# A change to a kernel

A Trainium2 kernel in Tile. Each change is traced through the code before it is run; then its result is given, and at the end why.

## The inputs

From the reference program:

~~~python
D_MODEL = 1024
BATCH = 1
SEQ = 256
DEPTH = 1
CONV_WIDTH = 512
CONV_KERNEL = 31
N_HEADS = 8
QK_NOPE_DIM = 64
QK_ROPE_DIM = 32
V_HEAD_DIM = 64
Q_LORA_RANK = 384
KV_LORA_RANK = 256
ROPE_THETA = 10000.0
Q_BLOCK = 128
QK_HEAD_DIM = QK_NOPE_DIM + QK_ROPE_DIM
MLA_WIDTH = N_HEADS * V_HEAD_DIM
D_FF = 2816
FFN_KERNEL = 3
N_BRANCHES = 2
NORM_EPS = 1e-6
IN_SPLITS = (2 * CONV_WIDTH, Q_LORA_RANK, KV_LORA_RANK, QK_ROPE_DIM, N_BRANCHES * D_MODEL)
D_IN = 2 * CONV_WIDTH + Q_LORA_RANK + KV_LORA_RANK + QK_ROPE_DIM + N_BRANCHES * D_MODEL
DEPTH_2 = 2
CHUNK = 64
RMS_EPS = 1e-6
POOL_WINDOWS = (2, 4, 8, 16)
N_POOL_GROUPS = len(POOL_WINDOWS)
POOL_WIDTH = D_MODEL // 2
POOL_GROUP = POOL_WIDTH // N_POOL_GROUPS
CONV_CH = D_MODEL // 2
CONV_K = 3
MIX_IN0 = POOL_WIDTH + 3 * CONV_CH
HEAD_DIM = 64
N_Q_HEADS = D_MODEL // HEAD_DIM
N_KV_HEADS = 2
Q_PER_KV = N_Q_HEADS // N_KV_HEADS
WINDOW = 128
WINDOW_CHUNKS = -(-WINDOW // CHUNK)
N_BUCKETS = 32
MAX_DISTANCE = 128
def setup_inputs(seed=0):
    out = dict(first_inputs(seed))
    for name, value in second_inputs(seed + 1).items():
        if name != "x":
            out[name + "_2"] = value
    return out
def setup_inputs(seed=0):
    import zlib
    import numpy as np
    out = dict(_drawn_inputs(seed))
    spreads = {}
    factors = {'conv_ln_b': 2.702,
     'q_norm_g': 8.0,
     'kv_norm_g': 3.246,
     'ev_norm_ffn_2': 3.09,
     'od_norm_mix_2': 3.952,
     'od_sinks_2': 64.0,
     'od_b_o_2': 10.242,
     'od_norm_ffn_2': 2.67,
     'final_norm_2': 23.222,
     'od_b_qkv_2': 3.76}
    for name, (base, spread) in spreads.items():
        noise = np.random.default_rng([zlib.crc32(name.encode()), seed]).standard_normal(out[name].shape)
        drawn = base * np.exp(spread * noise) if base else spread * noise
        out[name] = __import__('jax').numpy.asarray(drawn.astype(out[name].dtype))
    for name, factor in factors.items():
        out[name] = (out[name] * factor).astype(out[name].dtype)
    return out
~~~

## The kernel

This version passes the check below. Parts that the changes do not touch are left out, as marked.

~~~python
import math
from collections import deque
from contextlib import ExitStack
import numpy as np
import concourse.bass as bass
import concourse.bacc as bacc
import concourse.tile as tile
from concourse import mybir
from concourse.bass_utils import run_bass_kernel_spmd
F32 = mybir.dt.float32
F32R = mybir.dt.float32r
I32 = mybir.dt.int32
AF = mybir.ActivationFunctionType
ALU = mybir.AluOpType
AX = mybir.AxisListType
PSUM = bass.MemoryType.PSUM
T = 256
D = 1024
KD = 8
FF = 2816
KF = 22
FE = 3584
NE = 8
H1 = 8
EPS = 1e-6
BAND = 384
TWO_PI = 6.283185307179586
C1 = 6.28125
C2 = 0.0019350051879882812
C3 = TWO_PI - C1 - C2
NCAP = 128
EARLY = 0
MANUAL = False
N_MORE = 5
LEAD0 = 8
LEAD1 = 13
N_HALF = 5
AHEAD = 3
NBG = 5
PG = 8
HASTE = 300
CONV_FIRST = 15
BRIEF = {"hl", "bias", "xqh", "xql", "K", "Q", "gate", "V", "P", "cy", "csq"}
PLAIN = {("conv_in", 0), ("conv_in", 1)} | {("gates", i) for i in range(PG)}
N_MM = 5
N_RAW = 6
N_PAIR = 26
def _tiles(w, cols, k0=0, kn=None):
    kt = w.shape[0] // 128
    kn = kt if kn is None else kn
    v = w.reshape(kt, 128, w.shape[1])[k0:k0 + kn][:, :, cols]
    return np.ascontiguousarray(v.transpose(1, 0, 2)).reshape(128, -1)
def _span(a, n):
    return np.arange(a, a + n)
def _perm_heads():
    return np.concatenate([np.concatenate([_span(64 * i, 64), _span(64 * (8 + i), 64)]) for i in range(8)])
def _dense_chunks():
    out = []
    def full(name, tag, k, starts, n=256):
        for s in starts:
            out.append((name, tag, _span(s, n), 0, k))
    for a in (0, 512, 256, 768):
        full("w_in", "conv_in", 8, [a])
    kr = 1664
    swap = np.concatenate([_span(kr + 16, 16), _span(kr, 16)])
    rope = np.concatenate([_span(kr - 64, 64), _span(kr, 32), swap])
    qkv = np.concatenate([_span(1024, 640), rope])
    for i in range(3):
        out.append(("w_in", "lat", qkv[256 * i:256 * i + 256], 0, 8))
    full("w_in", "gates", 8, [1696 + 256 * i for i in range(EARLY)])
    for half in range(2):
        cols = []
        for h in range(4 * half, 4 * half + 4):
            b = 96 * h
            cols += [_span(b, 96), _span(b + 80, 16), _span(b + 64, 16)]
        out.append(("w_uq", "uq", np.concatenate(cols), 0, 3))
    kn = np.concatenate([_span(128 * h, 64) for h in range(8)])
    vn = kn + 64
    out.append(("w_ukv", "ukv", np.concatenate([kn, vn]), 0, 2))
    full("w_in", "gates", 8, [1696 + 256 * i for i in range(EARLY, 8)])
    full("w_conv_out", "conv_out", 4, [0, 512], 512)
    full("w_mla_out", "mla_out", 4, [0, 512], 512)
    full("w_out", "out1", 8, [0, 256, 512, 768])
    for i in range(11):
        full("w_ffn_up", "ffn1", 8, [256 * i, FF + 256 * i])
    def down(name, tag):
        for c in range(4):
            for k0, kn in ((0, 8), (8, 8), (16, 6)):
                out.append((name, tag, _span(256 * c, 256), k0, kn))
    down("w_ffn_down", "down1")
    full("ev_w_in_2", "ev_in", 8, [0, 256, 1024, 1536, 1280, 1792, 512, 768])
# ... lines 92 to 95 left out
    down("ev_ffn_down_2", "down2")
    out.append(("od_w_qkv_2", "kv", _span(1024, 256), 0, 8))
    q = _perm_heads()
    for i in range(4):
        out.append(("od_w_qkv_2", "q", q[256 * i:256 * i + 256], 0, 8))
    full("od_w_o_2", "od_out", 8, [0, 256, 512, 768])
    return out
CHUNKS = _dense_chunks()
SIZES = [len(c[2]) * c[4] for c in CHUNKS]
STARTS = np.concatenate([[0], np.cumsum(SIZES)]).astype(np.int64) * 128
_VECS = [
# ... lines 107 to 112 left out
POFF = {}
NP = 0
# ... lines 115 to 117 left out
def _vec(a):
    a = np.asarray(a)
    a = a.reshape(-1, a.shape[-1])
    r, c = a.shape
    return np.ascontiguousarray(a.reshape(r, c // 128, 128).transpose(2, 1, 0)).reshape(128, -1)
def _trig_columns():
    inv = (1.0 / (np.float32(10000.0) ** (np.arange(0, 32, 2, dtype=np.float32) / np.float32(32)))).astype(np.float32)
    p = np.arange(128)
    freq = inv[p % 16]
    turn = np.where(p < 96, 0.25, np.where(p < 112, 0.5, 0.0)).astype(np.float32)
    phase = (turn.astype(np.float64) * TWO_PI).astype(np.float32)
    return np.stack([freq, turn, phase], 1).astype(np.float32)
def _counts():
    t = np.arange(16, dtype=np.float32) + 1
    rows = [np.float32(1.0) / np.minimum(t, np.float32(w)) for w in (2, 4, 8, 16)]
    return np.broadcast_to(np.concatenate(rows).astype(np.float32), (128, 64))
def _buckets():
    nb, ex = 16, 8
    rel = np.arange(BAND) - 255
    n = np.abs(rel)
    nf = np.maximum(n, 1).astype(np.float32)
    large = ex + (np.log(nf / np.float32(ex)) / np.float32(math.log(128 / ex)) * np.float32(nb - ex)).astype(np.int32)
    large = np.minimum(large, nb - 1)
    b = np.where(rel > 0, nb, 0) + np.where(n < ex, n, large)
    return (np.arange(32)[:, None] == b[None, :]).astype(np.float32)
def _at(j, part):
    if part == 4:
        return 6 * j + 8 if j < 6 else 40
    return part + (6 * j - 2 if j else 0)
def _square_consts():
    i = np.eye(128, dtype=np.float32)
    u = np.triu(np.ones((128, 128), np.float32), 1)
    j = np.broadcast_to(np.arange(128, dtype=np.float32), (128, 128))
    return np.concatenate([i, u, j], 1)
def _layout(a):
# ... lines 153 to 157 left out
    for (name, _, cols, k0, kn), s, z in zip(CHUNKS, STARTS, SIZES):
# ... lines 159 to 176 left out
    for n, (s, c) in POFF.items():
        pv[:, s:s + c] = g[n] if n in ("trig", "count") else _vec(g[n])
    return {
        "x_t": np.ascontiguousarray(g["x"][0].reshape(T, 8, 128).transpose(2, 1, 0)).reshape(128, 2048),
# ... lines 181 to 184 left out
        "sinks": g["od_sinks_2"].reshape(1, 16),
        "final": g["final_norm_2"].reshape(1, D),
    }
class Stream:
    def __init__(self, k, srcs, plain):
        self.k, self.srcs, self.plain, self.wide, self.lead = k, srcs, plain, None, LEAD0
        self.loaded = self.split = self.used = 0
        self.halves = [(i, q) for i, (_, n) in enumerate(srcs) for q in range(1 if i in plain else -(-n // 1024))]
        self.raw, self.parts = {}, {}
    def load(self, upto):
        nc = self.k.nc
        while self.loaded < min(upto, len(self.srcs)):
            i = self.loaded
            ap, n = self.srcs[i]
            more = self.wide is not None and (i - self.wide) % (N_RAW + N_MORE) < N_MORE
            t = (self.k.more if more else self.k.raw).tile([128, 2048], F32, name="raw")
            nc.sync.dma_start(t[:, :n], ap)
            self.raw[i] = t
            self.loaded += 1
    def halve(self):
# ... lines 205 to 213 left out
        hi = self.k.whi.tile([128, 1024], F32R, name="whi")
        lo = self.k.wlo.tile([128, 1024], F32R, name="wlo")
        v = t[:, 1024 * q:1024 * q + n]
        nc.scalar.activation(hi[:, :n], v, AF.Copy)
        nc.vector.tensor_sub(lo[:, :n], v, hi[:, :n].bitcast(F32))
        self.parts.setdefault(i, []).append((hi, lo, n))
    def next(self, kn, held=0):
        i = self.used
        self.load(i + self.lead)
        while self.split < len(self.halves) and (self.halves[self.split][0] <= i or self.ahead(i) < min(AHEAD, N_HALF - 2 - held)):
            self.halve()
        self.used += 1
        cols = self.srcs[i][1] // kn
        out = []
        for hi, lo, n in self.parts.pop(i):
            out += [(hi[:, c:c + cols], lo if lo is None else lo[:, c:c + cols]) for c in range(0, n, cols)]
        return out
    def ahead(self, i):
        return sum(len(v) for j, v in self.parts.items() if j > i)
class Act:
    def __init__(self, tiles):
        self.p = tiles
    def __getitem__(self, i):
        return self.p[i // 2][:, i % 2]
class Body:
    def __init__(self, tc, ctx, aps, dbg=None, stop=None):
        self.tc, self.nc, self.ctx, self.a, self.dbg_aps, self.stop = tc, tc.nc, ctx, aps, dbg or {}, stop
        self.bg = deque()
    def dbg(self, name, act, n=128):
        if name in self.dbg_aps:
            for i, t in enumerate(act.p):
                t = t if t.dtype == F32 else t.bitcast(F32)
                self.nc.gpsimd.dma_start(self.dbg_aps[name][:n, 2 * i:2 * i + 2], t[:n])
    def par(self, name, i=0, n=1):
        s, _ = POFF[name]
        return self.vecs[:, s + i:s + i + n]
    def pair(self, name, dt=F32, shape=(128, 2, 256)):
        return (self.bp if name in BRIEF and self.bp else self.pp).tile(list(shape), dt, name=name, tag="pair")
    def act(self, name, n, dt=F32):
        return Act([self.pair(name, dt) for _ in range(n // 2)])
    def parts(self, name, n=8):
        return self.act(name + "h", n, F32R), self.act(name + "l", n, F32R)
    def row(self, name, shape=(128, 256), dt=F32):
        return self.rp.tile(list(shape), dt, name=name, tag="row")
    def small(self, name, n):
        return self.sm.tile([128, n], F32, name=name, tag=f"s{n}")
    def bank(self, shape=(128, 2, 256), name="mm", bufs=N_MM):
        return self.ps.tile(list(shape), F32, name=name, bufs=bufs)
    def aux(self, shape=(128, 2, 256)):
        return self.bank(shape, "aux", 8 - N_MM)
    def run_bg(self, n=1):
        for _ in range(n):
            while self.bg:
                g = self.bg[0]
                if next(g, "end") == "end":
                    self.bg.popleft()
                    continue
                self.bg.rotate(-1)
                break
    def drain_bg(self):
        while self.bg:
            self.run_bg()
    def mm(self, out, a, b, start, stop):
        self.nc.tensor.matmul(out, a, b, start=start, stop=stop, skip_group_check=True)
    def next(self, kn, held=0):
        self.w = self.st.next(kn, held)
    def mm3(self, ps, kn, nf, x, k0=0, first=True, last=True, c0=0):
        for k, (hi, lo) in enumerate(self.w):
            xh, xl = (None, None) if lo is None else (x[0][k0 + k], x[1][k0 + k])
            for f in range(nf):
                cs = slice(c0 + 128 * f, c0 + 128 * f + 128)
                if lo is None:
                    self.mm(ps[:, f], hi[:, cs], x[2][k0 + k], first and k == 0 and f == 0, last and k == kn - 1)
                    continue
                self.mm(ps[:, f], hi[:, cs], xh, first and k == 0 and f == 0, False)
                self.mm(ps[:, f], hi[:, cs], xl, False, False)
                self.mm(ps[:, f], lo[:, cs], xh, False, last and k == kn - 1)
    def dense(self, x, kn=8, c0=0, new=True, k0=0):
        if new:
            self.next(kn)
        ps = self.bank()
        self.mm3(ps, kn, 2, x, k0, c0=c0)
        return ps
    def halve(self, h, l, src, scale=None):
        nc = self.nc
        if scale is None:
            nc.scalar.activation(h, src, AF.Copy)
            nc.vector.tensor_sub(l, src, h.bitcast(F32))
        else:
            nc.scalar.activation(h, src, AF.Identity, scale=scale)
            nc.vector.scalar_tensor_tensor(l, src, scale, h.bitcast(F32), op0=ALU.mult, op1=ALU.subtract)
    def halve_scaled(self, dst, j, src, name):
        for f in range(2):
            self.halve(dst[0][2 * j + f], dst[1][2 * j + f], src[:, f], self.par(name, 2 * j + f))
    def stat(self):
        return {"acc": self.pair("acc"), "n": 0}
    def stat_add(self, s, v):
        nc = self.nc
        if s["n"] == 0:
            nc.scalar.activation(s["acc"], v, AF.Square)
        else:
            sq = self.pair("sq")
            nc.scalar.activation(sq, v, AF.Square)
            nc.vector.tensor_add(s["acc"], s["acc"], sq)
        s["n"] += 1
    def total(self, tiles):
        ps = self.aux()
        for i, t in enumerate(tiles):
            self.mm(ps[:, 0], self.ones, t, i == 0, i == len(tiles) - 1)
        return ps[:, 0]
    def inv_rms(self, name, ps, n):
        r = self.row(name)
        self.nc.scalar.activation(r, ps, AF.Sqrt, scale=1.0 / n, bias=self.eps)
        self.nc.vector.reciprocal(r, r)
        return r
    def stat_rms(self, name, s, n=D):
        return self.inv_rms(name, self.total([s["acc"][:, 0], s["acc"][:, 1]]), n)
    def both(self, t):
        return t[:, None, :].to_broadcast([128, 2, 256])
    def body(self):
        tc, nc, ctx, a = self.tc, self.nc, self.ctx, self.a
        self.n_raw = N_RAW
        pool = lambda n, b, **kw: ctx.enter_context(tc.tile_pool(name=n, bufs=b, **kw))
        self.cp = pool("cp", 1)
        self.raw, self.whi, self.wlo = pool("rawp", self.n_raw), pool("whip", N_HALF), pool("wlop", N_HALF)
        self.sm, self.rp, self.pp = pool("sm", 8), pool("rp", 8), pool("pp", N_PAIR)
        self.brief = ExitStack()
        self.bp = self.brief.enter_context(tc.tile_pool(name="bp", bufs=4 * N_MORE))
        self.ps = pool("psp", 1, space=PSUM)
        self.dram = pool("dramp", 1, space=bass.MemoryType.DRAM)
        if MANUAL:
            ctx.enter_context(tc.manual_schedule())
        else:
            ctx.enter_context(tc.manual_schedule(engines={mybir.EngineType.SP}))
        wd, we = a["w_dense"], a["w_exp"]
        srcs = [(bass.AP(tensor=wd.tensor, offset=wd.offset + int(s), ap=[[z, 128], [1, z]]), z)
# ... lines 350 to 354 left out
        self.vecs = self.cp.tile([128, NP], F32, name="vecs")
# ... lines 356 to 358 left out
        self.sq = self.cp.tile([128, 384], F32, name="squares")
        nc.gpsimd.dma_start(self.sq, a["squares"])
        self.ident, self.upper, self.iota = (self.sq[:, 128 * i:128 * i + 128] for i in range(3))
        self.ones = self.cp.tile([128, 128], F32, name="ones")
        nc.vector.memset(self.ones, 1.0)
        self.eps = self.cp.tile([128, 1], F32, name="eps")
        nc.vector.memset(self.eps, EPS)
        self.st.load(3)
        self.identr = self.cp.tile([128, 128], F32R, name="identr")
# ... lines 368 to 405 left out
    def block1(self):
        nc = self.nc
        u = self.cp.tile([128, 4, 286], F32, name="wide")
# ... lines 409 to 411 left out
        for i in range(2):
            x = self.xn if i else self.xg
            val, gate, z = self.dense(x), self.dense(x), self.pair("z")
            y = u[:, 2 * i:2 * i + 2, 15:271]
            if i == 0:
                nc.vector.tensor_mul(y, val, self.both(self.rstd))
                nc.vector.tensor_mul(z, gate, self.both(self.rstd))
                val, gate = y, z
            nc.scalar.activation(z, gate, AF.Sigmoid)
            nc.vector.tensor_mul(y, val, z)
        lat = self.act("lat", 6)
        kr, t = self.pair("kr"), self.pair("krt")
        for i in range(3):
            p = self.dense(self.xn)
            if i < 2:
                nc.scalar.activation(lat.p[i], p, AF.Copy)
            else:
                nc.scalar.activation(lat[4], p[:, 0], AF.Copy)
                nc.vector.tensor_mul(t[64:96, 0], p[64:96, 1], self.tg[64:96])
                nc.vector.tensor_mul(t[64:96, 1], p[96:, 1], self.tg[96:])
            self.run_bg(2)
        self.K, self.Q = self.act("K", 8), self.act("Q", 8)
# ... lines 434 to 437 left out
        for name, a, b, n in (("q", 0, 3, 384), ("kv", 3, 5, 256)):
# ... lines 439 to 442 left out
            for k in range(a, b):
                nc.vector.scalar_tensor_tensor(lat[k], lat[k], self.par(name + "_norm_g", k - a), r,
                                               op0=ALU.mult, op1=ALU.mult)
                self.halve(lp[0][k], lp[1][k], lat[k])
        gates = self.act("gate", 16)
        self.gate_i = 0
        def gate():
            p = self.dense(self.xn)
            nc.scalar.activation(gates.p[self.gate_i], p, AF.Copy)
            self.gate_i += 1
            self.run_bg(NBG)
        for _ in range(EARLY):
            gate()
        cb = self.both(self.tg)
        for half in range(2):
# ... lines 458 to 472 left out
        V = []
        for b in range(2):
            p = self.bank((128, 512))
            ts = slice(128 * b, 128 * b + 128)
            for k in range(2):
# ... lines 478 to 481 left out
                self.mm(p, kh, lo, False, k == 1)
            V.append(self.pair("V", shape=(128, 512)))
            nc.scalar.activation(V[b], p, AF.Copy)
        self.dbg("Q", self.Q, 96)
# ... lines 486 to 488 left out
        for _ in range(CONV_FIRST):
            next(conv)
        self.bg.append(conv)
        self.bg.append(self.mla(V, o))
        for _ in range(EARLY, 8):
            gate()
        self.drain_bg()
        self.dbg("ch", self.conv[0])
        with self.tc.issue_after(self.last_exp.ins):
            for g in gates.p:
                nc.scalar.activation(g, g, AF.Sigmoid)
# ... lines 500 to 514 left out
        self.dbg("x1", self.x)
    def project(self, y, gname, bias=None):
        s, xn = self.stat(), self.parts("xn")
        for j in range(4):
            self.residual(j, self.dense(y), s, xn, gname, bias)
        self.rstd, self.xn = self.stat_rms("rstd", s), xn
    def residual(self, j, ps, s, xn, gname, bias=None):
        nc = self.nc
        x = self.x.p[j]
        if bias is None:
            nc.vector.tensor_add(x, ps, x)
        else:
            for f in range(2):
                nc.vector.scalar_tensor_tensor(x[:, f], ps[:, f], self.par(bias, 2 * j + f), x[:, f],
                                               op0=ALU.add, op1=ALU.add)
        self.stat_add(s, x)
        if xn is not None:
            self.halve_scaled(xn, j, x, gname)
    def conv31(self, u):
        nc = self.nc
        y = self.act("cy", 4)
        n = 0
        for c in range(4):
# ... lines 538 to 547 left out
        for p in y.p:
            nc.vector.tensor_sub(p, p, self.both(mu))
        sq = self.act("csq", 4)
        for p, q in zip(y.p, sq.p):
            nc.scalar.activation(q, p, AF.Square)
# ... lines 553 to 558 left out
        for c in range(4):
            nc.scalar.activation(y[c], y[c], AF.Silu, scale=self.par("conv_ln_g", c), bias=self.par("conv_ln_b", c))
        yield
        for i in range(2):
            self.halve(self.conv[0].p[i], self.conv[1].p[i], y.p[i])
    def mla(self, V, o):
        nc = self.nc
        scale = 96.0 ** -0.5
        P, PT = {}, {}
        po = None
        def scores(h):
# ... lines 570 to 576 left out
            for q in range(2):
                self.last_exp = nc.scalar.activation(p[:, q], ps[:, q], AF.Exp, bias=mx[:, q:q + 1], scale=scale,
                                                     accum_out=mx[:, 2 + q:3 + q])
            nc.vector.reciprocal(mx[:, 2:], mx[:, 2:])
# ... lines 581 to 583 left out
        def turn(h):
            ps = self.aux()
            for k in range(2):
                for q in range(2):
                    nc.tensor.transpose(ps[:, k, 128 * q:128 * q + 128], P[h][:, q, 128 * k:128 * k + 128], self.ident)
            t = self.pair("PT")
            nc.scalar.activation(t, ps, AF.Copy)
            PT[h] = t
# ... lines 592 to 608 left out
    def ffn_mul(self, g, u):
        h, l = self.pair("hh", F32R), self.pair("hl", F32R)
        self.nc.vector.tensor_mul(g, g, u)
        self.halve(h, l, g)
        self.hid[0].p.append(h)
        self.hid[1].p.append(l)
    def down(self, done):
        for j in range(4):
            ps = self.bank()
            for k0, kn in ((0, 8), (8, 8), (16, 6)):
                self.next(kn)
                self.mm3(ps, kn, 2, self.hid, k0, k0 == 0, k0 == 16)
            done(j, ps)
    def ffn1(self):
# ... lines 623 to 625 left out
        for i in range(11):
            ys = []
            for part in range(2):
# ... lines 629 to 631 left out
                for f in range(2):
                    t = 22 * part + 2 * i + f
                    w = lambda j: self.par("ffn_dw_w", 3 * t + j)
                    nc.scalar.activation(y[:, f], z[:, f], AF.Identity, scale=w(1), bias=self.par("ffn_dw_b", t))
                    nc.vector.scalar_tensor_tensor(y[:, f, 1:], z[:, f, :255], w(0), y[:, f, 1:],
                                                   op0=ALU.mult, op1=ALU.add)
                    nc.vector.scalar_tensor_tensor(y[:, f, :255], z[:, f, 1:], w(2), y[:, f, :255],
                                                   op0=ALU.mult, op1=ALU.add)
                if part == 0:
                    nc.scalar.activation(y, y, AF.Silu)
                ys.append(y)
            self.ffn_mul(ys[0], ys[1])
        s, s2 = self.stat(), self.stat()
        xn, x2 = self.parts("xn"), self.act("x", 8)
        def done(j, ps):
            self.residual(j, ps, s, None, None)
            for f in (2 * j, 2 * j + 1):
                nc.scalar.activation(x2[f], self.x[f], AF.Identity, scale=self.par("norm_f_g", f))
            self.halve_scaled(xn, j, x2.p[j], "ev_norm_mix_2")
            self.stat_add(s2, x2.p[j])
# ... lines 652 to 662 left out
    def even(self):
        nc = self.nc
        rb = self.both(self.rstd)
        pw = self.pair("poolw", shape=(128, 4, 128))
        nc.gpsimd.dma_start(pw, self.a["pool_w"].rearrange("p (g c) -> p g c", g=4))
        u = self.wide
        nc.gpsimd.memset(u[:, :, :16], 0.0)
        ping = [self.cp.tile([128, 272], F32, name=f"ping{i}") for i in range(2)]
# ... lines 671 to 676 left out
        def pool():
            for g in range(4):
                ug = u[:, g, :272]
                for n in range(g + 1):
                    src, d = (ping[(n + 1) % 2] if n else ug), ping[n % 2]
                    nc.vector.tensor_add(d[:, 16:], src[:, 16:], src[:, 16 - (1 << n):272 - (1 << n)])
                yield
# ... lines 684 to 692 left out
                yield
        self.bg.append(pool())
        self.bias_table()
        cs = []
        for i in range(2):
# ... lines 698 to 702 left out
            for f in range(2):
# ... lines 704 to 706 left out
                nc.vector.scalar_tensor_tensor(c[:, f, 2:], z[:, f, :254], w(0), c[:, f, 2:], op0=ALU.mult, op1=ALU.add)
            cs.append(c)
            self.run_bg(2)
        for i in range(2):
            t = self.pair("t")
            nc.vector.tensor_mul(t, self.dense(self.xn), rb)
            nc.vector.tensor_mul(t, t, cs[i])
            self.halve(y[0].p[2 + i], y[1].p[2 + i], t)
            self.run_bg(2)
        self.drain_bg()
        self.dbg("yh", y[0])
        self.project(y, "ev_norm_ffn_2")
        self.dbg("x3", self.x)
    def ffn2(self):
        nc = self.nc
        rb = self.both(self.rstd)
        self.hid = Act([]), Act([])
        for i in range(11):
            g, u = self.pair("y"), self.pair("z")
            nc.vector.tensor_mul(g, self.dense(self.xn), rb)
            nc.scalar.activation(g, g, AF.Silu)
            nc.vector.tensor_mul(u, self.dense(self.xn), rb)
            self.ffn_mul(g, u)
        s, xn = self.stat(), self.parts("xq")
        self.bias_load()
        self.down(lambda j, ps: self.residual(j, ps, s, xn, "od_norm_mix_2"))
        self.rstd, self.xn = self.stat_rms("rstd", s), xn
        self.dbg("x4", self.x)
    def bias_table(self):
        nc = self.nc
        oh, rb = self.pair("buckets", shape=(32, BAND)), self.row("relb", (32, 16))
        nc.gpsimd.dma_start(oh, self.a["buckets"])
        nc.gpsimd.dma_start(rb, self.a["rel_bias"])
        ps = self.aux((128, BAND))
        self.mm(ps[:16], rb, oh, True, True)
        t = self.pair("band", shape=(16, BAND))
        nc.scalar.activation(t, ps[:16], AF.Copy)
        self.skew = self.dram.tile([16, 128 * BAND], F32, name="skew")
        nc.gpsimd.dma_start(self.skew.rearrange("h (q r) -> h q r", q=128),
                            t[:, None, :].to_broadcast([16, 128, BAND]))
    def bias_load(self):
        nc = self.nc
        self.bias = Act([self.pair("bias") for _ in range(8)])
        for i, t in enumerate(self.bias.p):
            src = bass.AP(tensor=self.skew.tensor, offset=self.skew.offset + 2 * i * 128 * BAND + 127,
                          ap=[[BAND - 1, 128], [128 * BAND, 2], [1, 256]])
            nc.gpsimd.dma_start(t, src)
            nc.gpsimd.memset(t[:64, :, 192:], -1e30)
            nc.gpsimd.memset(t[64:, :, :64], -1e30)
    def odd(self):
        nc, ctx = self.nc, self.ctx
        rb = self.both(self.rstd)
        self.sinks = self.small("sinks", 16)
        nc.gpsimd.dma_start(self.sinks, self.a["sinks"].partition_broadcast(128).rearrange("p a t -> p (a t)"))
        gw = self.pair("gw", shape=(128, 8, 8))
        nc.vector.tensor_mul(gw, self.par("od_router_2", 0, 64).rearrange("p (k e) -> p k e", e=NE),
                             self.par("od_norm_ffn_2", 0, 8)[:, :, None].to_broadcast([128, 8, 8]))
        kv, z = self.pair("kv"), self.pair("z")
        nc.vector.tensor_mul(z, self.dense(self.xn), rb)
        for f in range(2):
            nc.scalar.activation(kv[:, f], z[:, f], AF.Identity, bias=self.par("b_kv", f))
        ps = self.aux((128, 2, 128))
        for b in range(2):
            nc.tensor.transpose(ps[:, b], kv[:, 1, 128 * b:128 * b + 128], self.ident)
        V = self.row("V2", (128, 2, 128))
        nc.scalar.activation(V, ps, AF.Copy)
        o = self.parts("o")
        stages = [self.attend(i, kv, V, o) for i in range(8)]
        self.Q = Act([])
        live = []
        def step():
            for g in live[::-1]:
                if next(g, "end") == "end":
                    live.remove(g)
        for j in range(4):
            p, z, q = self.dense(self.xn), self.pair("z"), self.pair("q")
            nc.vector.tensor_mul(z, p, rb)
            for f in range(2):
                nc.scalar.activation(q[:, f], z[:, f], AF.Identity, bias=self.par("b_q", 2 * j + f))
            self.Q.p.append(q)
            for i in (2 * j, 2 * j + 1):
                live.append(stages[i])
                step()
        while live:
            step()
        self.brief.close()
        self.bp = None
        self.more = ctx.enter_context(self.tc.tile_pool(name="more", bufs=N_MORE, reuse_waits="tile"))
        self.st.wide, self.st.lead = self.st.loaded, LEAD1
        s = self.stat()
        self.x0 = [[self.pair("x0", shape=(128, 512)) for _ in range(2)] for _ in range(2)]
        self.xt = [[self.pair("xt", shape=(128, 512)) for _ in range(2)] for _ in range(2)]
        self.low = self.small("low", 8)
        nc.vector.tensor_scalar(self.low, self.iota[:, :NE], -8.0, None, op0=ALU.add)
        lg = self.aux((128, 2, 8))
        self.ex = {}
        for j in range(4):
            ps = self.dense(o)
            with self.tc.high_priority(offset=HASTE):
                x = self.x.p[j]
                for f in range(2):
                    nc.vector.scalar_tensor_tensor(x[:, f], ps[:, f], self.par("od_b_o_2", 2 * j + f), x[:, f],
                                                   op0=ALU.add, op1=ALU.add)
                for f in range(2):
                    for b in range(2):
                        self.mm(lg[:, b], x[:, f, 128 * b:128 * b + 128], gw[:, 2 * j + f], j + f + b == 0, j + f == 4)
                ps = self.aux()
                for f in range(2):
                    for b in range(2):
                        nc.tensor.transpose(ps[:, b, 128 * f:128 * f + 128], x[:, f, 128 * b:128 * b + 128], self.ident)
                if j == 3:
                    place = self.rank(lg)
                cs = slice(256 * (j % 2), 256 * (j % 2) + 256)
                for b in range(2):
                    nc.scalar.activation(self.x0[b][j // 2][:, cs], ps[:, b], AF.Copy)
                if j == 3:
                    place()
                    S = self.slots(0)
                    xe = self.feats(0, S)
        for x in self.x.p:
            self.stat_add(s, x)
        self.dbg("x5", self.x)
        self.weigh(s)
        self.weights(0, S, xe)
    def attend(self, i, kv, V, o):
        nc = self.nc
        s1, s0 = self.pair("s1"), self.row("s0", (128, 2, 128))
        for g in range(2):
            h, r = 8 * g + i, slice(64 * g, 64 * g + 64)
            ps = self.aux((128, BAND))
            self.mm(ps[:, :256], self.Q[i][r, 128:], kv[r, 0], True, True)
            self.mm(ps[:, 256:], self.Q[i][r, :128], kv[r, 0, :128], True, True)
            nc.vector.scalar_tensor_tensor(s1[:, g], ps[:, :256], 0.125, self.bias[h], op0=ALU.mult, op1=ALU.add)
            nc.vector.scalar_tensor_tensor(s0[:, g], ps[:, 256:], 0.125, self.bias[h][:, 128:], op0=ALU.mult, op1=ALU.add)
        m = self.small("m", 16)
        mx, nm, sm, se = (m[:, 4 * n:4 * n + 4].rearrange("p (b g) -> p b g", b=2) for n in range(4))
# ... lines 843 to 848 left out
        for b, s in ((0, s0), (1, s1)):
            for g in range(2):
                nc.scalar.activation(s[:, g], s[:, g], AF.Exp, bias=nm[:, b, g:g + 1], accum_out=sm[:, b, g:g + 1])
        nc.scalar.activation(se, se, AF.Exp)
        nc.vector.tensor_add(sm, sm, se)
# ... lines 854 to 859 left out
        for g in range(2):
            ps = self.aux((128, BAND))
            for n, t in enumerate((s0[:, g], s1[:, g, :128], s1[:, g, 128:])):
                nc.tensor.transpose(ps[:, 128 * n:128 * n + 128], t, self.ident)
            pt.append(self.pair("pt", shape=(128, BAND)))
            nc.scalar.activation(pt[g], ps, AF.Copy)
        yield
# ... lines 867 to 872 left out
    def rank(self, lg):
        nc = self.nc
        sm = lambda n: self.cp.tile([128, 2, NE], F32, name=n)
        l, c, sel = sm("l"), sm("c"), sm("sel")
        oh1, oh2 = self.oh = sm("oh1"), sm("oh2")
        m = self.tops = self.cp.tile([128, 5, 2], F32, name="tops")
        up = lambda t: t[:, :, None].to_broadcast([128, 2, NE])
        io = self.iota[:, None, :NE].to_broadcast([128, 2, NE])
        low = self.low[:, None, :].to_broadcast([128, 2, NE])
        nc.vector.tensor_copy(l, lg)
        def top(oh, mx, at):
            nc.vector.tensor_reduce(mx, l, axis=AX.X, op=ALU.max)
            nc.vector.tensor_tensor(c, l, up(mx), op=ALU.is_equal)
            nc.vector.scalar_tensor_tensor(c, c, -8.0, io, op0=ALU.mult, op1=ALU.add)
            nc.vector.tensor_reduce(at, c, axis=AX.X, op=ALU.min)
            nc.vector.tensor_tensor(oh, low, up(at), op=ALU.is_equal)
        top(oh1, m[:, 0], m[:, 2])
        nc.vector.scalar_tensor_tensor(l, oh1, -3e38, l, op0=ALU.mult, op1=ALU.add)
# ... lines 891 to 897 left out
        def place():
            nc.vector.scalar_tensor_tensor(self.place, pc[:, :2], 1.0, sel, op0=ALU.add, op1=ALU.mult)
            nc.vector.tensor_scalar(self.place, self.place, -1.0, None, op0=ALU.add)
            self.sel = sel
        return place
    def weigh(self, s):
# ... lines 904 to 911 left out
        rs = self.small("rs", 2)
        nc.scalar.activation(rs, ps[:, :, 0], AF.Sqrt, scale=1.0 / D, bias=self.eps)
        nc.vector.reciprocal(rs, rs)
        w1, w2 = m[:, 3], m[:, 4]
# ... lines 916 to 921 left out
        self.scal = self.cp.tile([128, 2, NE, 2], F32, name="scal")
# ... lines 923 to 926 left out
    def slots(self, e):
        S = self.row("S", (128, 2, NCAP))
        for b in range(2):
            self.nc.vector.tensor_scalar(S[:, b], self.iota, self.place[:, b, e:e + 1], None, op0=ALU.is_equal)
        return S
    def weights(self, e, S, xe):
        nc = self.nc
        S_t = self.row("St", (128, T), F32R)
        ps = self.aux((128, 258))
        for b in range(2):
            self.mm(ps[:, 256:], S[:, b], self.scal[:, b, e], b == 0, b == 1)
        for b in range(2):
            nc.tensor.transpose(ps[:, 128 * b:128 * b + 128], S[:, b], self.ident)
        cs = self.small("cs", 2)
        nc.vector.tensor_copy(cs, ps[:, 256:])
        nc.scalar.activation(S_t, ps[:, :256], AF.Copy)
        self.ex[e] = {"St": S_t, "cw": cs[:, 0:1], "rs": cs[:, 1:2], "x": xe}
    def feats(self, e, S):
        xe = [[self.pair("xe" + n, F32R, (128, 4, NCAP)) for _ in range(2)] for n in "hl"]
        for i in range(4):
            ps = self.aux((128, 2, NCAP))
            h, ks = i // 2, (2 * i % 4, 2 * i % 4 + 1)
            for k in ks:
                for b in range(2):
                    self.mm(ps[:, k % 2], self.x0[b][h][:, 128 * k:128 * k + 128], S[:, b], b == 0, b == 1)
            for k in ks:
                self.halve(xe[0][h][:, k], xe[1][h][:, k], ps[:, k % 2], self.par("od_norm_ffn_2", 4 * h + k))
        return xe
    def gather(self, e):
        S = self.slots(e)
        yield
        xe = self.feats(e, S)
        yield
        self.weights(e, S, xe)
    def wide_mm(self, ps, x):
        for h in range(2):
            self.next(4)
            for k, (hi, lo) in enumerate(self.w):
                xh, xl = x[0][h][:, k], x[1][h][:, k]
                self.mm(ps, xh, hi, h + k == 0, False)
                self.mm(ps, xl, hi, False, False)
                self.mm(ps, xh, lo, False, h + k == 4)
    def expert(self, e, before):
        nc = self.nc
        x = self.ex[e]
        out = [self.bank((128, 512)) for _ in range(2)]
        def turn(h):
            ps = self.aux((128, 4, NCAP))
            for k in range(4):
                nc.tensor.transpose(ps[:, k], h[:, 128 * k:128 * k + 128], self.ident)
            t = [self.pair("ht" + n, F32R, (128, 4, NCAP)) for n in "hl"]
            self.halve(t[0], t[1], ps)
            return t
        def down(j, t):
            ws = []
            for n in range(2):
                self.next(2, 2 * n if j == 6 else 0)
                ws += self.w
                if j < 6:
                    for c in range(2):
                        half(j, t, ws, c, (2 * n, 2 * n + 1))
            if j == 6:
                for c in range(2):
                    half(j, t, ws, c, range(4))
        def half(j, t, ws, c, fs):
            cs = slice(512 * c, 512 * c + 512)
            for f in fs:
                hh, hl, (hi, lo) = t[0][:, f], t[1][:, f], ws[f]
                self.mm(out[c], hh, hi[:, cs], j + f == 0, False)
                self.mm(out[c], hl, hi[:, cs], False, False)
                self.mm(out[c], hh, lo[:, cs], False, j == 6 and f == 3)
        h = None
        for j in range(8):
            if j < 7:
                g = self.bank((128, 512))
                self.wide_mm(g, x["x"])
            if j == 0:
                before()
            if h is not None:
                t = turn(h)
            if j < 7:
                u = self.bank((128, 512))
                self.wide_mm(u, x["x"])
                h = self.pair("h", shape=(128, 512))
                nc.scalar.activation(h, g, AF.Silu, scale=x["rs"])
                nc.vector.scalar_tensor_tensor(h, u, x["rs"], h, op0=ALU.mult, op1=ALU.mult)
            if j:
                down(j - 1, t)
            self.run_bg()
        o = []
        for c in range(2):
            o.append([self.pair("o" + n, F32R, (128, 512)) for n in "hl"])
            self.halve(o[c][0], o[c][1], out[c], x["cw"])
        return x["St"], o, e == 0
    def scatter(self, S_t, o, first, after=lambda b, c: None):
        for c in range(2):
            for b in range(2):
                ps = self.aux((128, 512))
                st = S_t[:, 128 * b:128 * b + 128]
                self.mm(ps, st, o[c][0], True, False)
                self.mm(ps, st, o[c][1], False, True)
                self.nc.vector.tensor_add(self.xt[b][c], ps, (self.x0 if first else self.xt)[b][c])
                after(b, c)
    def count(self):
        nc = self.nc
        pc = self.aux((128, NE))
        for b in range(2):
            self.mm(pc, self.ones, self.sel[:, b], b == 0, b == 1)
        most, top = self.small("most", 1), self.cp.tile([128, 1], I32, name="topi")
        nc.vector.tensor_reduce(most, pc, axis=AX.X, op=ALU.max)
        nc.vector.tensor_copy(top, most)
        self.late = self.cp.tile([128, 2, NE], F32, name="late")
        nc.vector.tensor_scalar(self.late, self.place, -float(NCAP), None, op0=ALU.add)
        self.most = nc.values_load(top[0:1, 0:1], min_val=0, max_val=T,
                                   skip_runtime_bounds_check_because="a count of tokens")
    def overflow(self):
        with self.tc.If(self.most > NCAP):
            for e in range(NE):
                self.late_expert(e, self.late)
    def late_expert(self, e, late):
        nc = self.nc
        we = self.a["w_exp"]
        def chunk(i, k):
            t = self.raw.tile([128, 2048], F32, name="raw")
            nc.sync.dma_start(t, we[e, i])
            return t.rearrange("p (k c) -> p k c", k=k)
        S, S_t = self.row("S", (128, 2, NCAP)), self.row("St", (128, T))
        for b in range(2):
            nc.vector.tensor_scalar(S[:, b], self.iota, late[:, b, e:e + 1], None, op0=ALU.is_equal)
        ps = self.aux((128, 258))
        for b in range(2):
            nc.tensor.transpose(ps[:, 128 * b:128 * b + 128], S[:, b], self.ident)
        for b in range(2):
            self.mm(ps[:, 256:], S[:, b], self.scal[:, b, e], b == 0, b == 1)
        nc.scalar.activation(S_t, ps[:, :256], AF.Copy)
        cs = self.small("cs", 2)
        nc.vector.tensor_copy(cs, ps[:, 256:])
        xe = []
        for h in range(2):
            ps = self.aux((128, 4, NCAP))
            xe.append(self.pair("xe", shape=(128, 4, NCAP)))
            for k in range(4):
                for b in range(2):
                    self.mm(ps[:, k], self.x0[b][h][:, 128 * k:128 * k + 128], S[:, b], b == 0, b == 1)
                nc.scalar.activation(xe[h][:, k], ps[:, k], AF.Identity, scale=self.par("od_norm_ffn_2", 4 * h + k))
        out = [self.bank((128, 512)) for _ in range(2)]
        for j in range(7):
            gu = []
            for part in range(2):
                ps = self.bank((128, 512))
                for h in range(2):
                    w = chunk(_at(j, 2 * part) + h, 4)
                    for k in range(4):
                        self.mm(ps, xe[h][:, k], w[:, k], h + k == 0, h + k == 4)
                gu.append(ps)
            t = self.pair("h", shape=(128, 512))
            nc.scalar.activation(t, gu[0], AF.Silu, scale=cs[:, 1:2])
            nc.vector.scalar_tensor_tensor(t, gu[1], cs[:, 1:2], t, op0=ALU.mult, op1=ALU.mult)
            ps = self.aux((128, 4, NCAP))
            for k in range(4):
                nc.tensor.transpose(ps[:, k], t[:, 128 * k:128 * k + 128], self.ident)
            ht = self.pair("ht", shape=(128, 4, NCAP))
            nc.scalar.activation(ht, ps, AF.Copy)
            for f in range(4):
                if f % 2 == 0:
                    w = chunk(_at(j, 4) + f // 2, 2)
                for c in range(2):
                    self.mm(out[c], ht[:, f], w[:, f % 2, 512 * c:512 * c + 512], j + f == 0, j + f == 9)
        for c in range(2):
            o = self.pair("o", shape=(128, 512))
            nc.scalar.activation(o, out[c], AF.Copy, scale=cs[:, 0:1])
            for b in range(2):
                py = self.aux((128, 512))
                self.mm(py, S_t[:, 128 * b:128 * b + 128], o, True, True)
                nc.vector.tensor_add(self.xt[b][c], py, self.xt[b][c])
    def moe(self):
        nc = self.nc
        last = None
        for e in range(NE):
            if e + 1 < NE:
                self.bg.append(self.gather(e + 1))
            if e == 1:
                self.count()
            last_out = last
            last = self.expert(e, lambda: last_out and self.scatter(*last_out))
            self.drain_bg()
        fin = [self.cp.tile([128, 512], F32, name=f"final{c}") for c in range(2)]
        for c in range(2):
            nc.gpsimd.dma_start(fin[c], self.a["final"][:, 512 * c:512 * c + 512].partition_broadcast(128)
                                .rearrange("p a t -> p (a t)"))
        ss, y = self.small("ss", 4), {}
        def after(b, c):
            sq = self.pair("sq", shape=(128, 512))
            nc.scalar.activation(sq, self.xt[b][c], AF.Square, accum_out=ss[:, 2 * b + c:2 * b + c + 1])
            y[b, c] = self.pair("y", shape=(128, 512))
            nc.vector.tensor_mul(y[b, c], self.xt[b][c], fin[c])
        self.scatter(*last)
        self.overflow()
        for b in range(2):
            for c in range(2): after(b,c)
        r = self.small("r", 2)
        v = ss.rearrange("p (b c) -> p b c", c=2)
        nc.vector.tensor_add(r, v[:, :, 0], v[:, :, 1])
        nc.scalar.activation(r, r, AF.Sqrt, scale=1.0 / D, bias=self.eps)
        nc.vector.reciprocal(r, r)
        for b in range(2):
            for c in range(2):
                t = y[b, c]
                if c:
                    nc.scalar.activation(t, t, AF.Copy, scale=r[:, b:b + 1])
                else:
                    nc.vector.tensor_scalar(t, t, r[:, b:b + 1], None, op0=ALU.mult)
                (nc.scalar if c else nc.sync).dma_start(
                    self.a["out"][0, 128 * b:128 * b + 128, 512 * c:512 * c + 512], t)
def _program(tc, aps, dbg=None, stop=None):
    with ExitStack() as ctx:
        Body(tc, ctx, aps, dbg, stop).body()
def kernel(**inputs):
    arrays = _layout(inputs)
    nc = bacc.Bacc("TRN2", target_bir_lowering=False, num_devices=1)
    aps = {n: nc.dram_tensor(n, v.shape, mybir.dt.from_np(v.dtype), kind="ExternalInput").ap()
           for n, v in arrays.items()}
    aps["out"] = nc.dram_tensor("out", (1, T, D), F32, kind="ExternalOutput").ap()
    with tile.TileContext(nc) as tc:
        _program(tc, aps)
    r = run_bass_kernel_spmd(nc, [arrays], core_ids=[0])
    return r.results[0]["out"]
~~~

## The check

Each version is built for the chip and then run in the instruction-level simulator with its race detector on. The run must end, and the outputs must be finite and agree with the reference within bounds. A version can fail by a data race, a semaphore race, a deadlock, NaN or inf, wrong values, a read of memory that it has not written, or a refusal by the build. The simulator fills memory that was never written with NaN and refuses most reads of bytes that still belong to an earlier tile. Tile gives a tile its slot at its first write; tiles of one tag take their slots in the order in which the code first writes them, while other ready work may be reordered; a deadlock over slots is found when the kernel is built.

## Change 1, to the kernel above

~~~diff
--- before.py
+++ after.py
@@ -1041,9 +1041,10 @@
                                    skip_runtime_bounds_check_because="a count of tokens")
     def overflow(self):
         with self.tc.If(self.most > NCAP):
+            last = None
             for e in range(NE):
-                self.late_expert(e, self.late)
-    def late_expert(self, e, late):
+                last = self.late_expert(e, last)
+    def late_expert(self, e, last):
         nc = self.nc
         we = self.a["w_exp"]
         def chunk(i, k):
@@ -1051,8 +1052,9 @@
             nc.sync.dma_start(t, we[e, i])
             return t.rearrange("p (k c) -> p k c", k=k)
         S, S_t = self.row("S", (128, 2, NCAP)), self.row("St", (128, T))
-        for b in range(2):
-            nc.vector.tensor_scalar(S[:, b], self.iota, late[:, b, e:e + 1], None, op0=ALU.is_equal)
+        with self.tc.issue_after(last.ins) if last else ExitStack():
+            for b in range(2):
+                nc.vector.tensor_scalar(S[:, b], self.iota, self.late[:, b, e:e + 1], None, op0=ALU.is_equal)
         ps = self.aux((128, 258))
         for b in range(2):
             nc.tensor.transpose(ps[:, 128 * b:128 * b + 128], S[:, b], self.ident)
@@ -1098,7 +1100,8 @@
             for b in range(2):
                 py = self.aux((128, 512))
                 self.mm(py, S_t[:, 128 * b:128 * b + 128], o, True, True)
-                nc.vector.tensor_add(self.xt[b][c], py, self.xt[b][c])
+                last = nc.vector.tensor_add(self.xt[b][c], py, self.xt[b][c])
+        return last
     def moe(self):
         nc = self.nc
         last = None
@@ -1110,7 +1113,7 @@
             last_out = last
             last = self.expert(e, lambda: last_out and self.scatter(*last_out))
             self.drain_bg()
-        fin = [self.cp.tile([128, 512], F32, name=f"final{c}") for c in range(2)]
+        fin = [self.pair("final", shape=(128, 512)) for _ in range(2)]
         for c in range(2):
             nc.gpsimd.dma_start(fin[c], self.a["final"][:, 512 * c:512 * c + 512].partition_broadcast(128)
                                 .rearrange("p a t -> p (a t)"))
~~~

### Trace

1. The hunks in order.
 - `overflow` starts `last = None` and chains `last = self.late_expert(e, last)` inside `tc.If(self.most > NCAP)`. No buffer changes.
 - `late_expert` takes `last` in place of `late`. The two `tensor_scalar` writes of `S` (tag `row`, 8 slots) now sit inside `issue_after(last.ins)` or an empty `ExitStack()`, and read `self.late[:, b, e:e + 1]`.
 - The closing loop of `late_expert` keeps the result of `tensor_add` in `last` and returns it.
 - `moe` takes `fin` from `self.pair("final", shape=(128, 512))`, tag `pair`, 26 slots, in place of two private `cp` tiles `final0` and `final1`.

2. The Python names in the first hunks.
 - Trip e=0 has `last = None`, so `self.tc.issue_after(last.ins) if last else ExitStack()` yields an empty `ExitStack`, imported at the top and valid in a `with`.
 - Inside the call the parameter is overwritten only in the final c, b loop, after its one use. Both loops run over `range(2)`, so four assignments occur and the returned value is the add for c=1, b=1.
 - Trip e=1 uses that object's `.ins`. `block1` takes `.ins` from the result of `nc.scalar.activation`, and a vector builder call returns its instruction through the same interface. Trips 2 to 7 are alike, and the value returned at e=7 is discarded. Nothing is undefined.

3. Who writes the moved read `self.late`? `count` runs at `e == 1` of `moe`, making `self.late = self.cp.tile([128, 2, NE], ...)` and filling it with `nc.vector.tensor_scalar(self.late, self.place, -float(NCAP), ...)`. `overflow` follows the whole loop. The former argument was the same tile, so the bytes, the shape and the `[128, 1]` scalar slice are the same, and the read is of written memory.

4. Can the added edge close a cycle?
 - The block traces two vector instructions, the compares into `S[:, 0]` and `S[:, 1]`, and each gets an edge to the previous expert's final `tensor_add`, on the same engine.
 - A cycle needs that add to wait for something in the next expert. Its inputs are `py`, a product of `S_t` and `o` of its own expert, and `self.xt[1][1]`. None comes from expert e+1.
 - Slots could supply the reverse edge. In tag `row` the code order is S(0), St(0), S(1), St(1). St(0) is written before S(1), so holding S(1) back holds back only later rows. Each expert uses two of eight slots.
 - The aux banks number 8 - 5 = 3. Expert 1's first aux tile depends on S(1) and is first written after expert 0's last `py`, also in code order.
 - On SP, `raw` loads for expert 1 may run ahead. They take slots after all of expert 0's chunks in code order, so they cannot starve expert 0. Every edge points backwards in code order.

5. Does the edge cross the `If` boundary? At e=0 there is no edge. For e=1 to 7 both ends lie inside the same `with self.tc.If`, which is scheduled as one unit. No vector instruction outside is tied to one that a skipped branch never runs.

6. Does a NoSync edge leave data unprotected? It adds an issue order and takes no dependence away. The compares still read `self.late` and `self.iota` through tracked tiles, and PE's transposes still wait for `S`. The chain through `self.xt` (read and written by each add) remains tracked. The Trainium skill, on the Vector engine, warns that DRAIN does not make a same-engine read-after-write safe. Here the new neighbour pair is the add into `xt` followed by a compare into `S`, which share no bytes.

7. The `fin` shape and pool. `pair` uses `self.bp` only if the name is in `BRIEF` and `self.bp` is set. `final` is not in `BRIEF`, and `odd` sets `self.bp = None`. So it comes from `pp` with tag `pair`. `[128, 512]` F32 is 2048 bytes per partition, equal to the default (128, 2, 256), so the slot does not grow. `cp` shrinks by 4096 bytes. Space is settled.

8. Is there a slot for `fin` when its DMA writes it?
 - At the end of expert 7 the long-lived pairs are `x0` (4) and `xt` (4). Expert 7 also holds `xe` (4, done once its last `wide_mm` runs), `h`, two `ht` per turn, and `o` (4).
 - Taking two turns in flight, 8 + 4 + 2 + 4 + 4 = 22. Two `fin` tiles make 24 of 26, and even a fuller pool only delays them: `xe`, `h` and `ht` are released by matmuls and transposes that precede the scatter and need nothing from `fin`.
 - In code order `o` is first written before `fin`, so `fin` cannot take a slot that `o` still needs. The gpsimd DMA waits on releases, and no earlier work waits on that DMA.

9. Can the `pair` tiles inside `overflow` overwrite `fin` or run out?
 - `fin` is read by `nc.vector.tensor_mul(y[b, c], self.xt[b][c], fin[c])`, called after `self.overflow()`. Its release depends on all accessors, so both slots stay held across the `If`.
 - Held there: `x0` 4, `xt` 4, `fin` 2 = 10, leaving 16 once `scatter(*last)` has released the four `o` tiles.
 - A late expert takes `xe` 2, then one `h` and one `ht` per j for seven trips, then two `o`. Each `h` is freed by its transposes, each `ht` by its down matmuls. The live set is about six, so neither trip 0 nor trip 7 is short.

10. After the `If`: four `sq` and four `y`. With `fin`, `xt` and `x0`, at most 10 + 8 = 18 slots are wanted. `fin[0]` is released after (b=1, c=0) and `fin[1]` after (1, 1). None of these eight first writes needs a slot that only a later one frees.

11. Is the new DMA into a recycled slot ordered? The old `final0` and `final1` had private bytes. Now the gpsimd DMA overwrites bytes that an earlier `pair` tile's readers used, so it must wait on those readers. The slot release depends on all accessors of the old tile, and the DMA's write is tracked against the later `tensor_mul`. The broadcast source and full `[128, 512]` destination are unchanged, so every byte read was written.

12. Partly omitted `rank` and `weigh` write `self.place` and `self.scal`; the diff touches neither. No faults were found. The riskiest access is `fin` living in rotating `pair` slots across the `If`; it is closed by the later read in `after`, which keeps the slots held, and by the count of 10 held out of 26. The edge in `late_expert` runs only backwards. The forecast is that the version passes.

Verdict before the run: it passes the check (chance of passing: 88 in 100).

### Result

The version deadlocked.

~~~text
DeadlockException: Deadlock detected!
Tile xe_17046 (needed by I-17032, BassTileConditionalBlock from kernel.py::1043) is waiting for a slot of tag 'pair' of pool 'pp' (bufs=26); only 10 of that tag's slots are held (by final_17011, final_17012, x0_7883, x0_7884, x0_7885, x0_7886, xt_7887, xt_7888, xt_7889, xt_7890), but this control-flow block can't start until as many are free as its body uses.
If the tiles on a line above must be live at the same time, raise bufs= for their tag or give some of them another tag.
  line 1153, in kernel: with tile.TileContext(nc) as tc:
~~~

## Trying a fix

The message says that the conditional block from `overflow` cannot start: its body's tile `xe_17046` needs a slot of tag `pair`, and 10 of 26 are held. Four are `x0`, four `xt`, both used inside the body; the other two are `final_17011` and `final_17012`. The DMAs into `fin` stand before `self.overflow()` and `after` reads `fin` behind it, so the block waits for releases that come only after it. It is refused with 26 - 10 = 16 free, so its body uses more than 16. Step 9 counted about six live tiles, whereas one `late_expert` creates 2 + 7 + 7 + 2 = 18. The `self.pair("final", ...)` line set this off. A repair must leave 18 free; filling `fin` after the block does that and keeps it in the shared pool.

~~~diff
--- before.py
+++ after.py
@@ -1114,8 +1114,4 @@
             last = self.expert(e, lambda: last_out and self.scatter(*last_out))
             self.drain_bg()
-        fin = [self.pair("final", shape=(128, 512)) for _ in range(2)]
-        for c in range(2):
-            nc.gpsimd.dma_start(fin[c], self.a["final"][:, 512 * c:512 * c + 512].partition_broadcast(128)
-                                .rearrange("p a t -> p (a t)"))
         ss, y = self.small("ss", 4), {}
         def after(b, c):
@@ -1126,4 +1122,8 @@
         self.scatter(*last)
         self.overflow()
+        fin = [self.pair("final", shape=(128, 512)) for _ in range(2)]
+        for c in range(2):
+            nc.gpsimd.dma_start(fin[c], self.a["final"][:, 512 * c:512 * c + 512].partition_broadcast(128)
+                                .rearrange("p a t -> p (a t)"))
         for b in range(2):
             for c in range(2): after(b,c)
~~~

First writes of tag `pair` follow code order, so `fin` takes its slots only after the block's tiles. The block then finds 8 held and 18 free, as in the kernel that passed with `fin` in `cp`. Afterwards `x0`, `xt`, `fin`, `sq` and `y` want at most 18 of 26. `after` runs later and finds `fin` bound. The remaining risk is that the new edges between late experts raise the body's need above 18, which is unlikely since they add no tile to the body. Chance of passing: 88 in 100.

The patched version passed the check.

The run confirms that with `fin` filled behind `self.overflow()` the block gets its slots; the patched version was not run on a chip. The patch cures the fault for the check and keeps both parts of the change, but gives up loading `final` ahead of the block. "A repair must leave 18 free" is too strong: the message shows only that 16 are too few, so 17 might do, and lowering the body's demand is another cure.

## Why change 1 failed

The deciding rule comes from the message: the control-flow block cannot start until as many slots are free as its body uses. Eight late experts create far more `pair` tiles than the tag has slots, and the body passed before the change, so it reuses slots, and its demand is not the number of its `pair` calls. With `fin` in private `cp` tiles, only the eight `x0` and `xt` slots of the tag were held across the block. No demand figure is printed; 17 or 18 is likely.

On a chip. The build stops while the instructions are being ordered, so no program exists and nothing reaches a chip.

The trace in hindsight. Step 9 went wrong: "The live set is about six, so neither trip 0 nor trip 7 is short." It had the right 10 held and 16 left, then set them against a live set estimated by hand, as for straight-line code, instead of against what the body uses and must find free before the block starts. Step 5 had already called the block "scheduled as one unit" and drew nothing from it for slots. The unchanged kernel was known to pass with two more slots free, and nothing in the trace showed that 16 are enough; that should have stopped the step.

Step 8 was right that `fin` gets its slots, since the message lists both tiles as holders, but it looked only at work before the `If`. Step 12 repeated the error of step 9 by taking "10 held out of 26" as the closing line: the two `fin` slots among the ten that it counted as safety are what left the block too few. Step 4 tested the added edges for a cycle; the patched version keeps those edges and passes.

To carry over. When a tile that lives across a Tile `If` moves into a tag that the block's body also uses, subtract every tile of that tag held across the block from `bufs` and compare the rest with what the body needs before it can start, not with a rough estimate of its live set.
